# A change to a kernel

A Trainium2 kernel in raw Bass. Each change is traced through the code before it is run; then its result is given, and at the end why.

## The inputs

From the reference program:

~~~python
D_MODEL = 1024
BATCH = 1
SEQ = 2048
DEPTH = 1
EPS = 1e-6
HEAD_DIM = 64
GLA_HEADS = 4
GLA_DK = 48
GLA_DV = 96
GLA_WIDTH = GLA_HEADS * GLA_DV
GLA_GATE_RANK = 16
GLA_GATE_TEMP = 16.0
GLA_CHUNK = 64
LRU_WIDTH = 256
LRU_BLOCKS = 8
LRU_BLOCK = LRU_WIDTH // LRU_BLOCKS
LRU_C = 8.0
LRU_CONV = 4
SWA_HEADS = 6
SWA_WIDTH = SWA_HEADS * HEAD_DIM
DILATED_PATTERNS = ((128, 1), (512, 4), (2048, 16))
SWA_BLOCK = 128
ROPE_THETA = 500000.0
ROPE_DIM = HEAD_DIM // 4
MIX_WIDTH = GLA_WIDTH + LRU_WIDTH + SWA_WIDTH
FFN_DIM = 2816
FFN_CONV = 3
IN_SPLITS = (GLA_HEADS * GLA_DK, GLA_HEADS * GLA_DK, GLA_WIDTH, GLA_WIDTH, GLA_GATE_RANK,
             LRU_WIDTH, LRU_WIDTH, SWA_WIDTH, SWA_WIDTH, SWA_WIDTH)
IN_COLS = sum(IN_SPLITS)
kernel_name = 'hymba_style_gla_rglru_dilated_swa_trunk'
_drawn_inputs = setup_inputs
def setup_inputs(seed: int = 0) -> dict:
    key = jax.random.key(seed)
    ks = jax.random.split(key, 22)
    a0 = jax.random.uniform(ks[12], (DEPTH, LRU_WIDTH), jnp.float32, minval=0.9, maxval=0.999)
    a_base = a0 ** (1.0 / LRU_C)
    lru_lambda = jnp.log(a_base) - jnp.log1p(-a_base)
    return {
        'x': jax.random.normal(ks[0], (BATCH, SEQ, D_MODEL), jnp.float32),
        'norm_mix': _gain(ks[1], (DEPTH, D_MODEL)),
        'w_in': _normal(ks[2], (DEPTH, D_MODEL, IN_COLS), D_MODEL ** -0.5),
        'gla_w_gate': _normal(ks[3], (DEPTH, GLA_GATE_RANK, GLA_HEADS * GLA_DK), GLA_GATE_RANK ** -0.5),
        'gla_b_gate': _normal(ks[4], (DEPTH, GLA_HEADS * GLA_DK), 0.1),
        'gla_norm': _gain(ks[5], (DEPTH, GLA_DV)),
        'lru_conv_w': _normal(ks[6], (DEPTH, LRU_CONV, LRU_WIDTH), LRU_CONV ** -0.5),
        'lru_conv_b': _normal(ks[7], (DEPTH, LRU_WIDTH), 0.02),
        'lru_w_a': _normal(ks[8], (DEPTH, LRU_BLOCKS, LRU_BLOCK, LRU_BLOCK), LRU_BLOCK ** -0.5),
        'lru_b_a': _normal(ks[9], (DEPTH, LRU_WIDTH), 0.1),
        'lru_w_x': _normal(ks[10], (DEPTH, LRU_BLOCKS, LRU_BLOCK, LRU_BLOCK), LRU_BLOCK ** -0.5),
        'lru_b_x': _normal(ks[11], (DEPTH, LRU_WIDTH), 0.1),
        'lru_lambda': lru_lambda,
        'lru_norm': _gain(ks[13], (DEPTH, LRU_WIDTH)),
        'swa_norm': _gain(ks[14], (DEPTH, SWA_WIDTH)),
        'w_out': _normal(ks[15], (DEPTH, MIX_WIDTH, D_MODEL), MIX_WIDTH ** -0.5),
        'norm_ffn': _gain(ks[16], (DEPTH, D_MODEL)),
        'ffn_w_up': _normal(ks[17], (DEPTH, D_MODEL, 2 * FFN_DIM), D_MODEL ** -0.5),
        'ffn_conv_w': _normal(ks[18], (DEPTH, FFN_CONV, 2 * FFN_DIM), FFN_CONV ** -0.5),
        'ffn_conv_b': _normal(ks[19], (DEPTH, 2 * FFN_DIM), 0.02),
        'ffn_w_down': _normal(ks[20], (DEPTH, FFN_DIM, D_MODEL), FFN_DIM ** -0.5),
        'norm_final': _gain(ks[21], (D_MODEL,)),
    }
def setup_inputs(seed=0):
    import zlib
    import numpy as np
    out = dict(_drawn_inputs(seed))
    spreads = {}
    factors = {'gla_b_gate': 4.209, 'lru_b_a': 5.98, 'lru_b_x': 4.622, 'ffn_conv_b': 4.633}
    for name, (base, spread) in spreads.items():
        noise = np.random.default_rng([zlib.crc32(name.encode()), seed]).standard_normal(out[name].shape)
        drawn = base * np.exp(spread * noise) if base else spread * noise
        out[name] = __import__('jax').numpy.asarray(drawn.astype(out[name].dtype))
    for name, factor in factors.items():
        out[name] = (out[name] * factor).astype(out[name].dtype)
    return out
~~~

## The kernel

This version passes the check below. Parts that the changes do not touch are left out, as marked.

~~~python
from contextlib import ExitStack
import numpy as np
import concourse.bass as bass
# ... lines 4 to 10 stand in the diff
P = 128
D = 1024
KT = D // P
S = 2048
# ... lines 15 to 18 left out
TILES = 23
# ... lines 20 to 32 left out
def input_projection(nc, x_t, norm_gain, w_tiles, proj_t):
    with ExitStack() as ctx:
        used = []
        ctx.callback(free_semaphores, nc, used)
        def sb(name, shape, dt=F32):
            return ctx.enter_context(nc.sbuf_tensor("ip_" + name, shape, dt))
# ... lines 39 to 93 left out
        def _(sp):
# ... lines 95 to 109 left out
            def store_first(n):
                sp.wait_ge(bank_free, 8 + n + 1)
                sp.dma_start(proj_t[n % 2][:, blk(n // 2)], staged[:, n % 2, :]).then_inc(stored[n % 2], 16)
            def store_tile(t):
                for b in range(BLOCKS):
                    sp.wait_ge(bank_free, BLOCKS * t + (8 + b + 1))
                    sp.dma_start(proj_t[t][:, blk(b)], staged[:, b % 2, :]).then_inc(stored[b % 2], 16)
# ... lines 117 to 155 left out
        def _(act):
            def weights_high(t, p, multiplied):
# ... lines 158 to 160 left out
                act.activation(w_hi[:, p, :, :], w_raw[:, :, :], ACT.Copy).then_inc(w_hi_ready, 1)
            def high(b):
                if b == 0:
                    act.wait_ge(x_first_loaded, 16)
                for k in range(KT):
                    if k == (KT // 2 if b == 0 else 0):
                        act.wait_ge(x_loaded[b % 2], 16 * (b // 2 + 1))
                    act.activation(x_hi[:, k, blk(b)], x_in[:, b % 2, k, :], ACT.Copy).then_inc(hi_ready, 1)
# ... lines 169 to 174 left out
            def root(b):
                act.wait_ge(sum_done, b + 1)
                act.activation(rstd[:, blk(b)], banks[SUM_BANK[b]][:, :], ACT.Sqrt, bias=eps[:, :],
                               scale=1.0 / D).then_inc(std_ready, 1)
# ... lines 179 to 198 left out
        def _(dve):
# ... lines 200 to 215 left out
            def drain(n, bank, b, use):
                dve.wait_ge(product_done, n + 1)
                dve.wait_ge(stored[bank % 2], 16 * (use + 1))
                dve.tensor_tensor(staged[:, bank % 2, :], banks[bank][:, :], rstd[:, blk(b)], ALU.mult).then_inc(bank_free, 1)
# ... lines 220 to 245 left out
        def _(pe):
            pe.wait_ge(consts_ready, 2)
            def project(n, bank, p, b):
                pe.wait_ge(bank_free, n + 1)
                product(pe, banks[bank][:, :],
                        [w_hi[:, p, k, :] for k in range(KT)], [w_lo[:, p, k, :] for k in range(KT)],
                        [x_hi[:, k, blk(b)] for k in range(KT)], [x_lo[:, k, blk(b)] for k in range(KT)],
                        (x_ready,) if isinstance(n, int) and n == 0 else None).then_inc(product_done, 1)
# ... lines 254 to 284 left out
            with pe.Fori(0, TURNS) as i:
                tile(2 * i + 3, 1)
                tile(2 * i + 4, 0)
HEADS = 6
HD = 64
GROUPS = HEADS // 2
DILATIONS = (1, 4, 16)
SPAN = 128
PAIRED = 32
SINGLE = 16
OW = HD + 1
ROW = HEADS * (OW + 1)
NEG = HEADS * OW
def attention_blocks():
    for pat, dil in enumerate(DILATIONS):
# ... lines 300 to 306 stand in the diff
        def sb(name, shape, dt=F32):
            return ctx.enter_context(nc.sbuf_tensor("at_" + name, shape, dt))
        def sem(name):
            used.append(nc.alloc_semaphore("at_" + name))
            return used[-1]
# ... lines 312 to 337 stand in the diff
        rotated = sem("rotated")
        times_cos = sem("times_cos")
        times_sin = sem("times_sin")
        roped = sem("roped")
        staged = sem("staged")
        q_staged = sem("q_staged")
        scores_ready = sem("scores_ready")
        max_ready = sem("max_ready")
        probs_ready = sem("probs_ready")
# ... lines 347 to 350 left out
        v_ready = sem("v_ready")
        o_done = sem("o_done")
        o_ready = sem("o_ready")
        stored = [sem(f"stored{i}") for i in range(2)]
        block = ctx.enter_context(nc.Block())
        blocks = list(attention_blocks())
        @block.sync
# ... lines 358 to 370 stand in the diff
                first = dil * SPAN * b + r
                rows = o_scratch[pat, first:first + dil * (SPAN - 1) + 1:dil, :]
                sp.wait_ge(o_ready, 2 * j + 6)
                sp.dma_start(rows, o_sb[:, j % 2, :]).then_inc(stored[j % 2], 16)
            for p in range(2):
                sp.wait_ge(stored[p], 16 * len(blocks) // 2)
# ... lines 377 to 382 stand in the diff
        def _(pool):
            pool.wait_ge(rope_in, 32)
            for a, loaded in enumerate((q_in, k_in)):
                pool.wait_ge(loaded, 16)
                with pool.Fori(0, BLOCKS // 2) as i:
# ... lines 388 to 394 left out
            for j, (pat, r, b) in enumerate(blocks):
                dil = DILATIONS[pat]
                first = dil * SPAN * b + r
# ... lines 398 to 400 left out
                if pat < 2:
                    prev = first - dil * SPAN if b else first
                    pool.tensor_copy(k_s[:, j % 2, :, 0:SPAN], tokens(1, prev, dil)).then_inc(staged, 1)
                    pool.tensor_copy(k_s[:, j % 2, :, SPAN:2 * SPAN], tokens(1, first, dil)).then_inc(staged, 1)
                else:
                    pool.tensor_copy(k_s[:, j % 2, :, 0:SPAN], tokens(1, first, dil)).then_inc(staged, 1)
                pool.tensor_copy(v_s[:, j % 2, :, :], tokens(2, first, dil)).then_inc(staged, 1)
        def staged_after(j, wide):
            return 3 * j + 3 if wide else 2 * j + (2 + PAIRED)
        @block.scalar
        def _(act):
            def neg_at(slot, hh, g):
                return neg[:, slot, 2 * g + hh:2 * g + hh + 1]
            def exps(j, slot, wide, g, fresh):
                width = (2 if wide else 1) * SPAN
                act.wait_ge(max_ready, GROUPS * j + (g + 1))
# ... lines 417 to 424 stand in the diff
                act.wait_ge(pt_done, GROUPS * j + 2)
                if not fresh:
                    act.wait_ge(o_done, j)
                act.activation(probs_t[:, 1, 0:n], t_bank[(slot + 1) % 2][:, 0:n], ACT.Copy).then_inc(pt_odd, 1)
# ... lines 429 to 445 stand in the diff
            for j in range(len(blocks)):
                wide = j < PAIRED
                if j == PAIRED:
                    turned_odd(j - 1, 1, True, False)
                for g in range(GROUPS):
                    exps(j, j % 2, wide, g, j == 0)
                    if g == 1 and j and j != PAIRED:
                        turned_odd(j - 1, 1 - j % 2, wide, j == 1)
                take_values(j)
                if j + 2 < len(blocks):
                    stage_queries(j + 2)
            turned_odd(PAIRED + SINGLE - 1, 1, False, False)
        @block.vector
        def _(dve):
            dve.sem_inc(o_ready, 4)
            dve.sem_inc(roped, 2)
            dve.sem_inc(times_sin, 2)
            for slot in range(2):
                dve.memset(v_tok[:, slot, :, :], 1.0).then_inc(v_ready, 1)
            dve.wait_ge(rope_in, 32)
            for a in range(2):
                with dve.Fori(0, BLOCKS // 2) as i:
                    for m in range(2 * GROUPS):
# ... lines 469 to 472 left out
                        dve.tensor_tensor(rope_s[:, m % 2, :], s_bank[m % 2][:, :], cos_sin[:, 1, at], ALU.mult).then_inc(times_sin, 1)
                        dve.wait_ge(times_sin, n + 3)
                        dve.wait_ge(times_cos, n + 1)
                        dve.tensor_tensor(qkv[:, a, m % GROUPS, at], rope_c[:, m % 2, :], rope_s[:, m % 2, :],
# ... lines 477 to 486 stand in the diff
                if not fresh:
                    dve.wait_ge(o_done, j)
                dve.tensor_copy(probs_t[:, g, 0:n], t_bank[(slot + g) % 2][:, 0:n]).then_inc(pt_even, 1)
            def take_sums(j, slot, uses):
                if uses is not None:
                    dve.wait_ge(stored[slot], uses)
                dve.wait_ge(o_done, j + 1)
                dve.tensor_copy(o_sb[:, slot, 0:NEG], o_bank[slot][:, 0:NEG]).then_inc(o_ready, 1)
                dve.wait_ge(max_ready, GROUPS * (j + 1))
                dve.tensor_copy(o_sb[:, slot, NEG:ROW], neg[:, slot, :]).then_inc(o_ready, 1)
            def start(j, slot, wide):
                for g in range(GROUPS):
                    if g == 0 and j:
                        dve.wait_ge(o_ready, 2 * j + 2)
                    maxima(j, slot, wide, g)
            def body(j, slot, wide, uses, last_fresh=False):
                if not last_fresh:
                    dve.wait_ge(o_ready, 2 * j + 2)
                maxima(j, slot, wide, 0)
                turned_even(j - 1, 1 - slot, wide, 0, last_fresh)
                maxima(j, slot, wide, 1)
                turned_even(j - 1, 1 - slot, wide, 2, last_fresh)
                maxima(j, slot, wide, 2)
                take_sums(j - 1, 1 - slot, uses)
            def finish(j, slot, wide):
                turned_even(j, slot, wide, 0, False)
# ... lines 513 to 531 stand in the diff
            pe.wait_ge(rope_in, 32)
            for a, loaded in enumerate((q_in, k_in)):
                pe.wait_ge(loaded, 16)
                with pe.Fori(0, BLOCKS // 2) as i:
                    for m in range(2 * GROUPS):
# ... lines 537 to 566 stand in the diff
                if g == 2:
                    pe.wait_ge(pt_even, 2 * j + 1)
                elif not fresh:
                    pe.wait_ge(pt_odd, j) if g == 0 else pe.wait_ge(pt_even, 2 * j)
                for c in range(4 if wide else 2):
                    ins = pe.transpose(t_bank[(slot + g) % 2][:, c * SPAN:(c + 1) * SPAN],
                                       probs[:, g, c * SPAN:(c + 1) * SPAN], idf[:, :])
                ins.then_inc(pt_done, 1)
            def sums(j, slot, wide, g):
                if g == 1:
                    pe.wait_ge(pt_odd, j + 1)
                else:
                    pe.wait_ge(pt_even, 2 * j + (1 if g == 0 else 2))
                if g == 0:
                    pe.wait_ge(v_ready, j + 3)
                    pe.wait_ge(o_ready, 2 * j + 1)
                for hh in range(2):
                    h = 2 * g + hh
                    out = o_bank[slot][:, h * OW:(h + 1) * OW]
                    if wide:
                        pe.matmul(out, probs_t[:, g, 2 * hh * SPAN:(2 * hh + 1) * SPAN], v_tok[:, 1 - slot, h, :], start=True, stop=False)
                        ins = pe.matmul(out, probs_t[:, g, (2 * hh + 1) * SPAN:(2 * hh + 2) * SPAN], v_tok[:, slot, h, :], start=False, stop=True)
                    else:
                        ins = pe.matmul(out, probs_t[:, g, hh * SPAN:(hh + 1) * SPAN], v_tok[:, slot, h, :], start=True, stop=True)
                if g == GROUPS - 1:
                    ins.then_inc(o_done, 1)
            def body(j, slot, wide, last_fresh=False):
                scores(j, slot, wide, 0, False)
                turn_probs(j - 1, 1 - slot, wide, 0, last_fresh)
                scores(j, slot, wide, 1, False)
                turn_probs(j - 1, 1 - slot, wide, 1, last_fresh)
                sums(j - 1, 1 - slot, wide, 0)
                turn_probs(j - 1, 1 - slot, wide, 2, last_fresh)
                scores(j, slot, wide, 2, False)
                sums(j - 1, 1 - slot, wide, 1)
                turn_v(j, slot, wide)
                sums(j - 1, 1 - slot, wide, 2)
            def start(j, slot, wide, fresh):
                for g in range(GROUPS):
                    scores(j, slot, wide, g, fresh)
                turn_v(j, slot, wide)
            def finish(j, slot, wide):
                for g in range(GROUPS):
                    turn_probs(j, slot, wide, g, False)
                    if g:
                        sums(j, slot, wide, g - 1)
# ... lines 613 to 627 stand in the diff
DV = 96
GP = GH // 2
CH = 128
# ... lines 631 to 634 left out
AW = GH * DV
def gated_linear_attention(nc, proj_t, gate_w, gate_b, chunk_starts, causal, ident, norm_gain, mix_t):
    with ExitStack() as ctx:
        used = []
        ctx.callback(free_semaphores, nc, used)
        def sb(name, shape, dt=F32):
            return ctx.enter_context(nc.sbuf_tensor("gl_" + name, shape, dt))
# ... lines 642 to 651 left out
        keep = sb("keep", [P, 2, CH], mybir.dt.uint32)
        idf = sb("idf", [P, P])
# ... lines 654 to 670 left out
        v_tok = sb("v_tok", [P, 2, AW])
# ... lines 672 to 680 left out
        def bank(name):
            return ctx.enter_context(nc.psum_tensor("gl_bank_" + name, [P, NB], F32))
        z_bank, v_bank, k_bank, st_bank = bank("z"), bank("v"), bank("k"), bank("st")
        s_bank = [bank(f"s{i}") for i in range(2)]
        o_bank = [bank(f"o{i}") for i in range(2)]
        consts_in = sem("consts_in")
# ... lines 687 to 704 left out
        o_ready = sem("o_ready")
# ... lines 706 to 721 left out
        def _(sp):
            def load(n, p):
                at = bass.ds(n * NB, NB)
                sp.dma_start(low_rank[:, p, :], proj_t[T_AQ, GLR_ROW:GLR_ROW + RANK, at]).then_inc(low_rank_loaded[p], 16)
                sp.dma_start(q_in[:, p, :, :], proj_t[T_AQ:T_AQ + 2, :, at].rearrange("g p s -> p g s")).then_inc(loaded[p], 16)
                sp.dma_start(k_in[:, p, :, :], proj_t[T_AK:T_AK + 2, :, at].rearrange("g p s -> p g s")).then_inc(loaded[p], 16)
                sp.dma_start(v_in[:, p, :, :], proj_t[T_AV:T_AV + 3, :, at].rearrange("g p s -> p g s")).then_inc(loaded[p], 16)
            for dst, src in ((w_gate[:, :, :], gate_w), (b_gate[:, :], gate_b), (starts[:, :], chunk_starts),
                             (keep[:, :, :], causal), (idf[:, :], ident), (gain[:, :], norm_gain)):
                sp.dma_start(dst, src).then_inc(consts_in, 16)
# ... lines 732 to 734 left out
            sp.dma_start(gate_r[:, :, :], proj_t[T_AR:T_AR + 3].rearrange("g p s -> p g s")).then_inc(r_loaded, 16)
# ... lines 736 to 745 left out
        def _(pe):
            pe.wait_ge(consts_in, 16 * 6)
# ... lines 748 to 762 left out
            def inner(c, chunk, p):
                if c:
                    pe.wait_ge(scores_ready, c)
                for h in range(GH):
                    m, b = h // 2, h % 2
                    rows = slice(64 * b, 64 * b + DK)
# ... lines 769 to 785 left out
            def output(c, chunk, p):
                pe.wait_ge(scores_ready, c + 1)
                if c:
                    pe.wait_ge(o_ready, c)
# ... lines 790 to 820 left out
        def _(act):
            act.wait_ge(consts_in, 16 * 6)
            def gate(n):
                for m in range(GP):
# ... lines 825 to 828 left out
                    act.activation(z[:, m, :], z_bank[:, :], ACT.Identity, bias=b_gate[:, m:m + 1]).then_inc(z_copied, 1)
# ... lines 830 to 832 left out
                act.activation(z_abs[:, :, :], z_abs[:, :, :], ACT.Exp, scale=-1.0).then_inc(act_step, 1)
                act.wait_ge(act_step, 2 * n + 1)
                act.activation(z_abs[:, :, :], z_abs[:, :, :], ACT.Ln, bias=1.0).then_inc(act_step, 1)
            def exps(n):
# ... lines 837 to 841 left out
                act.activation(e_cum[:, n % 2, :, :], cum[:, :, :], ACT.Exp, scale=1.0 / TEMP).then_inc(exps_ready, 1)
                act.wait_ge(dve_step, PRE * n + 5)
                act.activation(e_mid[:, :, :], to_mid[:, :, :], ACT.Exp, scale=1.0 / TEMP).then_inc(exps_ready, 1)
                act.activation(e_mid_inv[:, :, :], to_mid[:, :, :], ACT.Exp, scale=-1.0 / TEMP).then_inc(exps_ready, 1)
                act.wait_ge(dve_step, PRE * n + 8)
                act.activation(to_end[:, :, :], to_end[:, :, :], ACT.Exp, scale=1.0 / TEMP).then_inc(exps_ready, 1)
                act.activation(to_border[:, :, :], to_border[:, :, :], ACT.Exp, scale=1.0 / TEMP).then_inc(exps_ready, 1)
            def tokens(c):
                act.wait_ge(turned, c + 1)
                if c >= 2:
                    act.wait_ge(o_done, c - 1)
                act.activation(v_tok[:, c % 2, :], v_bank[:, 0:AW], ACT.Copy)
                act.activation(k_tok[:, c % 2, :, :], k_bank[:, 0:GP * P].rearrange("p (m k) -> p m k", m=GP), ACT.Copy
                               ).then_inc(tok_ready, 1)
# ... lines 856 to 897 left out
        def _(dve):
# ... lines 899 to 929 left out
            def factors(n, p):
# ... lines 931 to 934 left out
                scale = DK ** -0.5
# ... lines 936 to 950 left out
            def mask(c):
# ... lines 952 to 1011 left out
LTAPS = 4
C_TAP, C_BIAS, C_BA, C_BX, C_LAM, C_NORM = 0, 4, 5, 6, 7, 8
def recurrent_and_patterns(nc, proj_t, consts, gate_w, o_scratch, ident, swa_gain, mix_t):
    TURNS = S // (2 * P)
    PATS = len(DILATIONS)
    CW = HEADS * HD
    with ExitStack() as ctx:
        used = []
        ctx.callback(free_semaphores, nc, used)
        def sb(name, shape, dt=F32):
            return ctx.enter_context(nc.sbuf_tensor(name, shape, dt))
# ... lines 1023 to 1039 left out
        rows = sb("cb_rows", [P, 2, PATS, 2, ROW])
        neg = sb("cb_neg", [P, PATS, S // P, HEADS])
# ... lines 1042 to 1051 left out
        idf = sb("cb_idf", [P, P])
# ... lines 1053 to 1145 left out
        def _(dve):
# ... lines 1147 to 1150 left out
            def log_weights():
                dve.wait_ge(neg_in, 16 * PATS)
                dve.tensor_tensor(low[:, :, :], neg[:, 0, :, :], neg[:, 1, :, :], ALU.min).then_inc(prepared, 1)
                dve.wait_ge(prepared, 1)
                dve.tensor_tensor(low[:, :, :], low[:, :, :], neg[:, 2, :, :], ALU.min).then_inc(prepared, 1)
                dve.wait_ge(prepared, 2)
                for a in range(PATS):
                    dve.tensor_tensor(weight[:, a, :, :], low[:, :, :], neg[:, a, :, :], ALU.subtract).then_inc(prepared, 1)
# ... lines 1159 to 1179 left out
            def sum_squares(i):
                dve.wait_ge(squared, i + 1)
                dve.tensor_reduce(ss[:, 2 * i:2 * i + 2], o_squares[:, i % 2, :, :], AX.X, ALU.add).then_inc(summed, 1)
            def conv(m):
                dve.wait_ge(last_tap_ready, m + 1)
                dve.wait_ge(x_loaded[m], 16)
                for t in range(LTAPS - 1):
                    if t:
                        dve.wait_ge(conv_step, (LTAPS - 1) * m + t)
                    dve.scalar_tensor_tensor(out=xc[:, m, :], in0=x_in[:, m, t:t + S], scalar=c[:, m, t:t + 1], in1=xc[:, m, :],
                                             op0=ALU.mult, op1=ALU.add).then_inc(conv_step, 1)
            def softplus():
# ... lines 1192 to 1194 left out
                dve.tensor_tensor(sp8[:, :, 1:2], sp8[:, :, 1:2], sp8[:, :, 2:3], ALU.add).then_inc(small, 1)
# ... lines 1196 to 1203 left out
            def recurrence(m):
# ... lines 1205 to 1208 left out
                dve.tensor_tensor_scan(xc[:, m, :], r[:, m, :], root[:, m, :], 0.0, ALU.mult, ALU.add).then_inc(h_ready, 1)
# ... lines 1210 to 1274 left out
        def _(act):
            act.wait_ge(lr_consts_in, 32)
            for m in range(LT):
                act.wait_ge(x_loaded[m], 16)
                act.activation(xc[:, m, :], x_in[:, m, LTAPS - 1:], ACT.Identity, bias=c[:, m, C_BIAS:C_BIAS + 1],
                               scale=c[:, m, LTAPS - 1:LTAPS]).then_inc(last_tap_ready, 1)
            act.activation(sp8[:, :, 0:1], c[:, :, C_LAM:C_LAM + 1], ACT.Abs).then_inc(small_act, 1)
            act.wait_ge(small_act, 1)
            act.activation(sp8[:, :, 0:1], sp8[:, :, 0:1], ACT.Exp, scale=-1.0).then_inc(small_act, 1)
            act.wait_ge(small_act, 2)
            act.activation(sp8[:, :, 1:2], sp8[:, :, 0:1], ACT.Ln, bias=1.0).then_inc(small_act, 1)
            act.wait_ge(prepared, 2 + PATS)
            act.activation(weight[:, :, :, :], weight[:, :, :, :], ACT.Exp).then_inc(weight_ready, 1)
            for m in range(LT):
                for s, (dst, bias) in enumerate(((r, C_BA), (i_x, C_BX))):
                    for b in range(BLOCKS):
                        n = (LT * m + s) * BLOCKS + b
                        act.wait_ge(gates_done, n + 1)
                        act.activation(dst[:, m, blk(b)], lr_banks[n % 2][:, :], ACT.Sigmoid,
                                       bias=c[:, m, bias:bias + 1]).then_inc(gates_ready, 1)
            act.wait_ge(small, 4)
            act.wait_ge(gates_ready, 4 * BLOCKS)
            for m in range(LT):
                act.activation(root[:, m, :], r[:, m, :], ACT.Tanh, scale=sp8[:, m, 2:3]).then_inc(tanh_ready, 1)
            for m in range(LT):
                act.wait_ge(tanh_ready, m + 1)
                act.activation(r[:, m, :], r[:, m, :], ACT.Exp, scale=sp8[:, m, 3:4]).then_inc(a_ready, 1)
# ... lines 1302 to 1312 left out
            for b in range(BLOCKS):
                act.wait_ge(sums_done, b + 1)
                act.activation(lr_rstd[:, blk(b)], lr_banks[b % 2][:, :], ACT.Sqrt, bias=eps[:, :], scale=1.0 / LW).then_inc(lr_std_ready, 1)
            act.wait_ge(summed, TURNS)
            act.activation(cb_rstd[:, :], ss[:, :], ACT.Sqrt, bias=eps[:, :], scale=1.0 / CW).then_inc(cb_std_ready, 1)
            act.wait_ge(cb_consts_in, 32)
            for b in range(BLOCKS):
# ... lines 1320 to 1322 left out
                for g in range(GROUPS):
                    act.activation(out[:, b % 2, g, :], cb_banks[GROUPS * (b % 2) + g][:, :], ACT.Copy, scale=gain[:, g:g + 1]
                                   ).then_inc(cb_out_ready, 1)
        @block.tensor
        def _(pe):
# ... lines 1328 to 1346 left out
            for t in range(S // P):
                b = t // 4
                pe.wait_ge(o_n_ready, t + 1)
                if b >= 2 and t % 4 == 0:
                    pe.wait_ge(cb_out_ready, GROUPS * (b - 1))
                for g in range(GROUPS):
# ... lines 1353 to 1360 stand in the diff
    rope = np.zeros((P, 2, S), np.float32)
    rope[:, 0] = 1.0
    rotate = np.zeros((P, P), np.float32)
    for head in range(2):
        lo = slice(head * HD, head * HD + rot // 2)
        hi = slice(head * HD + rot // 2, head * HD + rot)
        rope[lo, 0] = rope[hi, 0] = np.cos(angle)
        rope[lo, 1] = rope[hi, 1] = np.sin(angle)
        for d in range(rot // 2):
            rotate[hi.start + d, lo.start + d] = -1.0
# ... lines 1371 to 1387 stand in the diff
HALVES = 2
HALF = S // HALVES
HB = HALF // NB
TAPS = 3
# ... lines 1392 to 1396 left out
def output_projection(nc, mix_t, x_t, w_slabs, norm_gain, rstd, x2_t, h_t, origin):
    with ExitStack() as ctx:
        used = []
        ctx.callback(free_semaphores, nc, used)
        def sb(name, shape, dt=F32):
            return ctx.enter_context(nc.sbuf_tensor("op_" + name, shape, dt))
# ... lines 1403 to 1497 left out
        def _(act):
            def weights_high(n):
                act.wait_ge(w_loaded[n % 2], 16 * (n // 2 + 1))
                act.activation(w_hi[:, :, n * 2 * P:(n + 1) * 2 * P], w_raw[:, n % 2, :, :], ACT.Copy).then_inc(w_hi_ready, 1)
            def high(b, ks):
                if b >= 2 and ks[0] == 0:
                    act.wait_ge(product_done, KT * (b - 1))
                for k in ks:
                    n = KT * b + k
                    act.wait_ge(mix_loaded[n % RING], 16 * (n // RING + 1))
                    act.activation(mix_hi[:, b % 2, k, :], mix_in[:, n % RING, :], ACT.Copy).then_inc(mix_hi_ready, 1)
# ... lines 1509 to 1515 left out
            def root(b):
                act.wait_ge(sum_done, b + 1)
                act.activation(rstd[:, blk(b)], sum_bank[:, :], ACT.Sqrt, bias=eps[:, :], scale=1.0 / D).then_inc(std_ready, 1)
# ... lines 1519 to 1547 left out
        def _(dve):
# ... lines 1549 to 1596 left out
            for b in range(BLOCKS):
                dve.wait_ge(x_loaded[b % 2], 16 * (b // 2 + 1))
                for m in range(KT):
# ... lines 1600 to 1604 left out
                    dve.tensor_tensor(at, banks[n % 4][:, :], at, ALU.add).then_inc(added, 1)
# ... lines 1606 to 1644 left out
def conv_ffn(nc, x2_t, h_t, slabs, w_down, conv, gains, rstd, a_t, x3_t, out_t, origin):
    with ExitStack() as ctx:
        used = []
        ctx.callback(free_semaphores, nc, used)
        def sb(name, shape, dt=F32):
            return ctx.enter_context(nc.sbuf_tensor("ff_" + name, shape, dt))
# ... lines 1651 to 1659 left out
        def placed(name, shape, offset, dt=F32):
# ... lines 1661 to 1696 left out
        consts_in = sem("consts_in")
# ... lines 1698 to 1741 left out
        X, Y, Z, SUM = (0, 5), (1, 6), (2, 7), (3, 4)
# ... lines 1743 to 1971 left out
        def _(act):
# ... lines 1973 to 2006 left out
            def tap(half, g, a):
# ... lines 2008 to 2013 left out
                act.activation(y[:, a, :], u[:, a, TAPS - 1:], ACT.Identity, bias=conv_all[:, g, a, TAPS:TAPS + 1],
                               scale=conv_all[:, g, a, TAPS - 1:TAPS]).then_inc(gate_tapped if a else val_tapped, 1)
# ... lines 2016 to 2103 left out
        def _(dve):
# ... lines 2105 to 2148 left out
            def convolve(half, g, a):
# ... lines 2150 to 2157 left out
                for s, t in enumerate((1, 0)):
                    if s:
                        dve.wait_ge(done, 2 * G + 1)
                    dve.scalar_tensor_tensor(out=y[:, a, :], in0=u[:, a, t:t + HALF], scalar=conv_all[:, g, a, t:t + 1], in1=y[:, a, :],
                                             op0=ALU.mult, op1=ALU.add).then_inc(done, 1)
# ... lines 2163 to 2173 left out
            def drain(half, p):
                dve.wait_ge(x2d_in, 16 * (2 * half + p + 1))
                for i in range(8):
# ... lines 2177 to 2179 left out
                    dve.tensor_tensor(at, banks[i][:, :], at, ALU.add).then_inc(drained, 1)
# ... lines 2181 to 2241 left out
        def _(pe):
            pe.wait_ge(consts_ready, 2)
            def multiply(half, m):
# ... lines 2245 to 2247 left out
                o, bank, first = {"A00": (B00, X, True), "S1": (T1, Y, True), "S2": (T2, X, False), "A01": (B10, Z, True),
# ... lines 2249 to 2252 left out
                if half and g < 2 and first:
                    pe.wait_ge(drained, 8 * 2 * half - 8 + bank[g] + 1)
# ... lines 2255 to 2273 left out
            def down(half, n):
# ... lines 2275 to 2277 left out
                for i in range(8):
                    b, o = i // OC, i % OC
                    if k == 0 and p == 0:
                        last = PAIRS * (half + 1) - 1
                        pe.wait_ge(moved, 4 * last + 3 if i == X[1] else 4 * last + 4 if i == Y[1] else 4 * last + 1)
# ... lines 2283 to 2286 left out
                    cols = slice(o * P, (o + 1) * P)
# ... lines 2288 to 2303 left out
def mixer_constants():
    starts = np.ones((P, NB), np.float32)
    starts[:, ::CH] = 0.0
    j = np.arange(P)[:, None]
    i = np.arange(CH)[None, :]
    return {"starts": starts, "causal": np.ascontiguousarray(np.broadcast_to((i >= j)[:, None, :], (P, 2, CH))).astype(np.uint32)}
def program(nc, t, out_t):
    proj_t = nc.dram_tensor("proj_t", [TILES, P, S], F32, kind="Internal").ap()
    o_scratch = nc.dram_tensor("o_scratch", [len(DILATIONS), S, ROW], F32, kind="Internal").ap()
    mix_t = nc.dram_tensor("mix_t", [KT, P, S], F32, kind="Internal").ap()
    x2_t = nc.dram_tensor("x2_t", [P, KT, S], F32, kind="Internal").ap()
    h_t = nc.dram_tensor("h_t", [7, P, KH, NB], F32, kind="Internal").ap()
    a_t = nc.dram_tensor("a_t", [PAIRS, P, S], F32, kind="Internal").ap()
    x3_t = nc.dram_tensor("x3_t", [P, OC, S], F32, kind="Internal").ap()
# ... lines 2318 to 2324 stand in the diff
        rstd = ctx.enter_context(nc.sbuf_tensor("ffn_rstd", [P, S], F32))
        output_projection(nc, mix_t, t["x_t"], t["w_out"], t["gains"][:, 0, :], rstd, x2_t, h_t, FFN_ORIGIN)
        conv_ffn(nc, x2_t, h_t, t["slabs"], t["w_down"], t["conv"], t["gains"], rstd, a_t, x3_t, out_t, FFN_ORIGIN)
def pad_heads(w):
    out = np.zeros(w.shape[:-1] + (GP * P,), np.float32)
# ... lines 2330 to 2332 left out
def kernel(**inputs):
    import concourse.bacc as bacc
    from concourse.bass_utils import run_bass_kernel_spmd as run
    a = {k: np.asarray(v) for k, v in inputs.items()}
    flat = np.ascontiguousarray
# ... lines 2338 to 2340 left out
    sizes = (GH * DK, GH * DK, AW, AW, RANK, LW, LW, HEADS * HD, HEADS * HD, HEADS * HD)
    aq, ak, av, ar, glr, bg, bi, cq, ck, cv = np.split(a["w_in"][0], np.cumsum(sizes)[:-1], axis=1)
    aq = pad_heads(aq)
    aq[:, GLR_ROW:GLR_ROW + RANK] = glr
    w = np.concatenate([aq, pad_heads(ak), av, ar, bg, bi, cq, ck, cv], axis=1)
# ... lines 2346 to 2348 left out
    arrays["gla_norm"] = per_channel(np.tile(a["gla_norm"][0], GH))
    per = [a["lru_conv_w"][0][t] for t in range(LTAPS)] + [a[n][0] for n in ("lru_conv_b", "lru_b_a", "lru_b_x", "lru_lambda", "lru_norm")]
    arrays["lru"] = flat(np.stack(per).reshape(C_NORM + 1, LT, P).transpose(2, 1, 0))
    lru_w = np.zeros((P, LT, 2, P), np.float32)
    bs = a["lru_w_a"].shape[-1]
    for s, name in enumerate(("lru_w_a", "lru_w_x")):
# ... lines 2355 to 2364 left out
    conv = np.concatenate([a["ffn_conv_w"][0], a["ffn_conv_b"]])
    arrays["conv"] = flat(conv.reshape(TAPS + 1, 2, PAIRS, P).transpose(3, 2, 1, 0))
    arrays["gains"] = flat(np.stack([per_channel(a["norm_ffn"][0]), per_channel(a["norm_final"])], axis=1))
# ... lines 2368 to 2370 left out
    tensors = {k: nc.dram_tensor("in_" + k, v.shape, mybir.dt.from_np(v.dtype), kind="ExternalInput").ap() for k, v in arrays.items()}
# ... lines 2372 to 2375 left out
~~~

## The check

Each version is built for the chip and then run in the instruction-level simulator with its race detector on. The run must end, and the outputs must be finite and agree with the reference within bounds. A version can fail by a data race, a semaphore race, a deadlock, NaN or inf, wrong values, a read of memory that it has not written, or a refusal by the build. The simulator fills memory that was never written with NaN and refuses most reads of bytes that still belong to an earlier tile. The race detector takes semaphore waits and drains, with what follows from them, as order. Queue order serves between TensorE's matmuls and transposes, except in the row-tile case below; on another engine it does not order a compute instruction's write after an earlier compute instruction's read, whatever the distance. It also counts as data races, when nothing orders them, two engines on one PSUM bank and 32-partition quadrant, reads included; two matmuls from different row tiles of one tiling mode into one bank and quadrant; and two Pool instructions in which different Q7 cores both read or both write the same 16 partitions, the cores being counted from each operand's start partition. A wait on an engine's compute instruction covers its earlier compute instructions. Most reads of SBUF or PSUM bytes last written under another tensor's name are refused, padding included.

## Change 1, to the kernel above

~~~diff
--- before.py
+++ after.py
@@ -4,7 +4,6 @@
 from concourse import mybir
 F32 = mybir.dt.float32
 F32R = mybir.dt.float32r
-BF16 = mybir.dt.bfloat16
 ALU = mybir.AluOpType
 ACT = mybir.ActivationFunctionType
 AX = mybir.AxisListType
@@ -300,7 +299,7 @@
         for r in range(dil):
             for b in range(S // dil // SPAN):
                 yield pat, r, b
-def dilated_attention(nc, proj_t, rope, rotate, masks, ident, ident_bf, head_scales, o_scratch):
+def dilated_attention(nc, proj_t, rope, rotate, masks, ident, o_scratch):
     with ExitStack() as ctx:
         used = []
         ctx.callback(free_semaphores, nc, used)
@@ -312,26 +311,25 @@
         qkv = sb("qkv", [P, 3, GROUPS, S])
         cos_sin = sb("cos_sin", [P, 2, S])
         rot_w = sb("rot_w", [P, P])
-        mask = sb("mask", [P, PAIRED, 2 * SPAN], BF16)
+        mask = sb("mask", [P, 2, 2 * SPAN])
         idf = sb("idf", [P, P])
-        head_scale = sb("head_scale", [P, 2])
-        idb = sb("idb", [P, P], BF16)
         rope_c = sb("rope_c", [P, 2, NB])
         rope_s = sb("rope_s", [P, 2, NB])
-        q_s = sb("q_s", [P, 2, GROUPS, 2, SPAN])
+        q_s = sb("q_s", [P, 2, GROUPS, SPAN])
         k_s = sb("k_s", [P, 2, GROUPS, 2 * SPAN])
         v_s = sb("v_s", [P, 2, GROUPS, SPAN])
         v_tok = sb("v_tok", [P, 2, HEADS, OW])
+        masked = sb("masked", [P, GROUPS, 2, 2 * SPAN])
         probs = sb("probs", [P, GROUPS, 4 * SPAN])
         probs_t = sb("probs_t", [P, GROUPS, 4 * SPAN])
         neg = sb("neg", [P, 2, HEADS])
         o_sb = sb("o_sb", [P, 2, ROW])
         def bank(name):
             return ctx.enter_context(nc.psum_tensor("at_" + name, [P, NB], F32))
-        s_bank = [bank(f"s{i}") for i in range(GROUPS)]
+        s_bank = [bank(f"s{i}") for i in range(4)]
         t_bank = [bank(f"t{i}") for i in range(2)]
         o_bank = [bank(f"o{i}") for i in range(2)]
-        v_bank = bank("v")
+        v_at = [s_bank[1][:, 2 * SPAN:3 * SPAN], s_bank[1][:, 3 * SPAN:], s_bank[3][:, 2 * SPAN:3 * SPAN]]
         consts_in = sem("consts_in")
         rope_in = sem("rope_in")
         q_in, k_in, v_in = sem("q_in"), sem("k_in"), sem("v_in")
@@ -358,13 +356,11 @@
         def _(sp):
             sp.dma_start(rot_w[:, :], rotate).then_inc(rope_in, 16)
             sp.dma_start(cos_sin[:, :, :], rope).then_inc(rope_in, 16)
-            sp.dma_start(head_scale[:, :], head_scales).then_inc(consts_in, 16)
             for a, (t, loaded) in enumerate([(T_CQ, q_in), (T_CK, k_in), (T_CV, v_in)]):
                 if a:
                     sp.wait_ge((q_in, k_in)[a - 1], 16)
                 sp.dma_start(qkv[:, a, :, :], proj_t[t:t + GROUPS].rearrange("g p s -> p g s")).then_inc(loaded, 16)
             sp.dma_start(idf[:, :], ident).then_inc(consts_in, 16)
-            sp.dma_start(idb[:, :], ident_bf).then_inc(consts_in, 16)
             sp.dma_start(mask[:, :, :], masks).then_inc(consts_in, 16)
             for j, (pat, r, b) in enumerate(blocks):
                 dil = DILATIONS[pat]
@@ -377,6 +373,8 @@
         UNITS = GROUPS * BLOCKS
         def unit_at(i, m):
             return bass.ds(i * (2 * NB) + m // GROUPS * NB, NB)
+        def score_at(g, hh, width):
+            return s_bank[2 * hh + g // 2][:, g % 2 * 2 * SPAN:g % 2 * 2 * SPAN + width]
         def tokens(a, start, dil):
             return qkv[:, a, :, start:start + dil * (SPAN - 1) + 1:dil]
         @block.gpsimd
@@ -417,8 +415,8 @@
                 if not fresh:
                     act.wait_ge(pt_done, GROUPS * j + (g - 2))
                 for hh in range(2):
-                    ins = act.activation(probs[:, g, hh * width:(hh + 1) * width], s_bank[g][:, hh * width:(hh + 1) * width],
-                                         ACT.Exp, bias=neg_at(slot, hh, g))
+                    ins = act.activation(probs[:, g, hh * width:(hh + 1) * width], masked[:, g, hh, 0:width],
+                                         ACT.Exp, bias=neg_at(slot, hh, g), scale=-1.0)
                 ins.then_inc(probs_ready, 1)
             def turned_odd(j, slot, wide, fresh):
                 n = (4 if wide else 2) * SPAN
@@ -429,17 +427,15 @@
             def stage_queries(j):
                 pat, r, b = blocks[j]
                 dil = DILATIONS[pat]
-                for hh in range(2):
-                    act.activation(q_s[:, j % 2, :, hh, :], tokens(0, dil * SPAN * b + r, dil), ACT.Copy,
-                                   scale=head_scale[:, hh:hh + 1]).then_inc(q_staged, 1)
+                act.activation(q_s[:, j % 2, :, :], tokens(0, dil * SPAN * b + r, dil), ACT.Copy,
+                               scale=-HD ** -0.5).then_inc(q_staged, 1)
             def take_values(j):
                 act.wait_ge(vt_done, j + 1)
                 if j:
                     act.wait_ge(o_done, j)
-                act.activation(v_tok[:, j % 2, :, 0:HD], v_bank[:, 0:HEADS * HD].rearrange("p (h d) -> p h d", h=HEADS),
-                               ACT.Copy).then_inc(v_ready, 1)
+                act.activation(v_tok[:, j % 2, 0:4, 0:HD], s_bank[1][:, 2 * SPAN:].rearrange("p (h d) -> p h d", h=4), ACT.Copy)
+                act.activation(v_tok[:, j % 2, 4:, 0:HD], v_at[2].rearrange("p (h d) -> p h d", h=2), ACT.Copy).then_inc(v_ready, 1)
             act.wait_ge(v_ready, 2)
-            act.wait_ge(consts_in, 16 * 4)
             act.wait_ge(roped, 2 + 2 * UNITS)
             stage_queries(0)
             stage_queries(1)
@@ -477,10 +473,14 @@
                                           ALU.add).then_inc(roped, 1)
             def maxima(j, slot, wide, g):
                 width = (2 if wide else 1) * SPAN
+                at = mask[:, min(blocks[j][2], 1), :] if wide else mask[:, 0, SPAN:]
                 dve.wait_ge(scores_ready, GROUPS * j + (g + 1))
-                dve.tensor_reduce(neg[:, slot, 2 * g:2 * g + 2],
-                                  s_bank[g][:, 0:2 * width].rearrange("p (h k) -> p h k", h=2), AX.X, ALU.max,
-                                  negate=True).then_inc(max_ready, 1)
+                if j:
+                    dve.wait_ge(probs_ready, GROUPS * (j - 1) + (g + 1))
+                for hh in range(2):
+                    ins = dve.tensor_tensor_reduce(masked[:, g, hh, 0:width], score_at(g, hh, width), at, 1.0, 0.0, ALU.add, ALU.min,
+                                                   accum_out=neg[:, slot, 2 * g + hh:2 * g + hh + 1])
+                ins.then_inc(max_ready, 1)
             def turned_even(j, slot, wide, g, fresh):
                 n = (4 if wide else 2) * SPAN
                 dve.wait_ge(pt_done, GROUPS * j + (g + 1))
@@ -513,19 +513,14 @@
                 turned_even(j, slot, wide, 2, False)
                 take_sums(j, slot, 16 * (j // 2))
             dve.wait_ge(v_ready, 2)
+            dve.wait_ge(consts_in, 16 * 2)
             start(0, 0, True)
-            body(1, 1, True, None, True)
-            body(2, 0, True, None)
-            body(3, 1, True, 16)
-            with dve.Fori(0, PAIRED // 2 - 2) as i:
-                body(2 * i + 4, 0, True, 16 * (i + 1))
-                body(2 * i + 5, 1, True, 16 * (i + 2))
+            for j in range(1, PAIRED):
+                body(j, j % 2, True, 16 * ((j - 1) // 2) if j > 2 else None, j == 1)
             finish(PAIRED - 1, 1, True)
             start(PAIRED, 0, False)
-            body(PAIRED + 1, 1, False, 16 * (PAIRED // 2))
-            with dve.Fori(0, SINGLE // 2 - 1) as i:
-                body(2 * i + (PAIRED + 2), 0, False, 16 * (i + PAIRED // 2))
-                body(2 * i + (PAIRED + 3), 1, False, 16 * (i + (PAIRED // 2 + 1)))
+            for j in range(PAIRED + 1, PAIRED + SINGLE):
+                body(j, j % 2, False, 16 * ((j - 1) // 2))
             finish(PAIRED + SINGLE - 1, 1, False)
         @block.tensor
         def _(pe):
@@ -537,30 +532,23 @@
                         pe.wait_ge(times_sin, UNITS * a + 2 * GROUPS * i + (m + 1))
                         pe.matmul(s_bank[m % 2][:, :], rot_w[:, :], qkv[:, a, m % GROUPS, unit_at(i, m)],
                                   start=True, stop=True).then_inc(rotated, 1)
-            pe.wait_ge(consts_in, 16 * 4)
+            pe.wait_ge(consts_in, 16 * 2)
             pe.wait_ge(times_sin, 2 + 2 * UNITS)
             def turn_v(j, slot, wide):
                 pe.wait_ge(v_ready, j + 2)
                 for g in range(GROUPS):
-                    ins = pe.transpose(v_bank[:, g * SPAN:(g + 1) * SPAN], v_s[:, slot, g, :], idf[:, :])
+                    ins = pe.transpose(v_at[g], v_s[:, slot, g, :], idf[:, :])
                 ins.then_inc(vt_done, 1)
             def scores(j, slot, wide, g, fresh):
                 width = (2 if wide else 1) * SPAN
                 if g == 0:
                     pe.wait_ge(staged, staged_after(j, wide))
-                    pe.wait_ge(q_staged, 2 * j + 2)
+                    pe.wait_ge(q_staged, j + 1)
                 if not fresh:
-                    pe.wait_ge(probs_ready, GROUPS * j + (g - 2))
-                if wide:
-                    at = mask[:, bass.ds(j, 1), :] if not isinstance(j, int) else mask[:, j:j + 1, :]
-                else:
-                    at = mask[:, 1:2, SPAN:2 * SPAN]
+                    pe.wait_ge(max_ready, GROUPS * j + (g - 2))
                 for hh in range(2):
-                    pe.matmul(s_bank[g][:, hh * width:(hh + 1) * width], idb[:, :], at.rearrange("p o k -> p (o k)"),
-                              start=(hh == 0), stop=False, skip_group_check=True)
-                for hh in range(2):
-                    ins = pe.matmul(s_bank[g][:, hh * width:(hh + 1) * width], q_s[:, slot, g, hh, :],
-                                    k_s[:, slot, g, 0:width], start=False, stop=(hh == 1), skip_group_check=True)
+                    rows = slice(HD * hh, HD * (hh + 1))
+                    ins = pe.matmul(score_at(g, hh, width), q_s[rows, slot, g, :], k_s[rows, slot, g, 0:width], start=True, stop=True)
                 ins.then_inc(scores_ready, 1)
             def turn_probs(j, slot, wide, g, fresh):
                 pe.wait_ge(probs_ready, GROUPS * j + (g + 1))
@@ -613,15 +601,13 @@
                 sums(j, slot, wide, GROUPS - 1)
             start(0, 0, True, True)
             body(1, 1, True, True)
-            with pe.Fori(0, PAIRED // 2 - 1) as i:
-                body(2 * i + 2, 0, True)
-                body(2 * i + 3, 1, True)
+            for j in range(2, PAIRED):
+                body(j, j % 2, True)
             finish(PAIRED - 1, 1, True)
             start(PAIRED, 0, False, False)
             body(PAIRED + 1, 1, False)
-            with pe.Fori(0, SINGLE // 2 - 1) as i:
-                body(2 * i + (PAIRED + 2), 0, False)
-                body(2 * i + (PAIRED + 3), 1, False)
+            for j in range(PAIRED + 2, PAIRED + SINGLE):
+                body(j, j % 2, False)
             finish(PAIRED + SINGLE - 1, 1, False)
 GH = 4
 DK = 48
@@ -1353,8 +1339,6 @@
                     ins = pe.transpose(cb_banks[GROUPS * (b % 2) + g][:, (t % 4) * P:(t % 4 + 1) * P], o_n[:, t % 4, g * P:(g + 1) * P], idf[:, :])
                 ins.then_inc(turned, 1)
 def shape_constants():
-    def bf16_bits(v):
-        return (np.ascontiguousarray(v).view(np.uint32) >> 16).astype(np.uint16)
     rot = HD // 4
     inv = (np.float32(500000.0) ** (-np.arange(0, rot, 2, dtype=np.float32) / np.float32(rot))).astype(np.float32)
     angle = np.arange(S, dtype=np.float32)[None, :] * inv[:, None]
@@ -1371,17 +1355,11 @@
             rotate[lo.start + d, hi.start + d] = 1.0
     q = np.arange(SPAN)[:, None]
     k = np.arange(SPAN)[None, :]
-    masks = np.zeros((P, PAIRED, 2 * SPAN), np.float32)
-    for j, (pat, r, b) in enumerate(attention_blocks()):
-        if j < PAIRED:
-            masks[:, j, :SPAN] = np.where((k >= q) & (b > 0), 0.0, -1e30)
-            masks[:, j, SPAN:] = np.where(k <= q, 0.0, -1e30)
-    ident = np.eye(P, dtype=np.float32)
-    head_scales = np.zeros((P, 2), np.float32)
-    for head in range(2):
-        head_scales[head * HD:(head + 1) * HD, head] = HD ** -0.5
-    return {"head_scales": head_scales, "rope": rope, "rotate": rotate, "masks": bf16_bits(masks), "ident": ident,
-            "ident_bf": bf16_bits(ident)}
+    masks = np.zeros((P, 2, 2 * SPAN), np.float32)
+    for later in range(2):
+        masks[:, later, :SPAN] = np.where((k >= q) & (later > 0), 0.0, 1e30)
+        masks[:, later, SPAN:] = np.where(k <= q, 0.0, 1e30)
+    return {"rope": rope, "rotate": rotate, "masks": masks, "ident": np.eye(P, dtype=np.float32)}
 FFN = 2816
 PAIRS = FFN // P
 OUT_SLABS = KT // 2
@@ -2318,7 +2296,7 @@
     with ExitStack() as ctx:
         ctx.enter_context(nc.sbuf_tensor("pad_to_1k", [P, 224], F32))
         input_projection(nc, t["x_t"], t["norm_mix"], t["w_in"], proj_t)
-        dilated_attention(nc, proj_t, t["rope"], t["rotate"], t["masks"].bitcast(BF16), t["ident"], t["ident_bf"].bitcast(BF16), t["head_scales"], o_scratch)
+        dilated_attention(nc, proj_t, t["rope"], t["rotate"], t["masks"], t["ident"], o_scratch)
         gated_linear_attention(nc, proj_t, t["gla_w_gate"], t["gla_b_gate"], t["starts"], t["causal"], t["ident"], t["gla_norm"], mix_t)
         recurrent_and_patterns(nc, proj_t, t["lru"], t["lru_w"], o_scratch, t["ident"], t["swa_norm"], mix_t)
     with ExitStack() as ctx:
~~~

### Trace

**Step 1. The diff, hunk by hunk.**
- Constants: `BF16` goes. `dilated_attention` loses `ident_bf` and `head_scales`, and the call matches.
- SBUF: `mask` becomes `[P, 2, 256]` fp32. `head_scale` and `idb` go. `q_s` loses its head dimension. `masked [P, 3, 2, 256]` is new.
- PSUM: `s_bank` grows from 3 to 4 banks and `v_bank` goes. `v_at` places the turned values in `s_bank[1]` columns 256:384 and 384:512, and in `s_bank[3]` columns 256:384.
- SP: two constant DMAs go, so `consts_in` ends at 32.
- `score_at(g, hh, width)` selects bank `2*hh + g//2`, column `g%2*256`.
- ACT: `exps` reads `masked` with `scale=-1.0`. `stage_queries` makes one copy. `take_values` reads `s_bank[1]` and `s_bank[3]`.
- DVE: `maxima` becomes `tensor_tensor_reduce` into `masked`, with `neg` as accumulator. Fori loops are unrolled.
- PE: mask matmuls go, the two heads use 64-row slices, and the bank wait moves from `probs_ready` to `max_ready`. Loops are unrolled.
- Host: masks are rebuilt with +1e30.

**Step 2. Space.** `mask` falls from 32\*256\*2 = 16384 to 2048 bytes per partition and `q_s` from 6144 to 3072, while `masked` adds 6144. SBUF use shrinks. PSUM holds 4 + 2 + 2 = 8 banks, exactly the eight available.

**Step 3. Is the arithmetic right?** The query scale is -1/8, so PSUM holds -s. Adding 0 or 1e30 and taking the minimum gives `neg` = -max. The exponential computes exp(-(-s + mask) + neg) = exp(s - max). If the `0.0` argument also seeds the minimum, `neg` is min(0, -max), still a usable offset that the later combination shares. For `b == 0`, row 0 of the mask blocks the previous half and keeps the causal half. The narrow blocks use `mask[:, 0, SPAN:]`, the causal half, 128 wide. Values look right.

**Step 4. Are the operands legal?** `tensor_tensor_reduce` has one input in PSUM and one in SBUF, within the limit of one PSUM tensor input. Shapes agree: `masked[:, g, hh, 0:width]`, `score_at(g, hh, width)` and `at` are `[P, width]`, and the accumulator is `[P, 1]`. Both matmul slices start at row 0 or 64 on both operands. The `take_values` views are 256 columns as 4×64 and 128 as 2×64.

**Step 5. Do the row tiles collide?** Head 0 uses rows 0:64 and banks 0 and 1; head 1 uses rows 64:128 and banks 2 and 3. The two row tiles of the half-height mode never share a bank. Value transposes use all 128 rows, another tiling mode. Every score matmul has `start=True, stop=True`, so no partial sum in these banks can lose its bits.

**Step 6. Constants and counts.** SP posts `idf` and `mask`, 32 in all, and PE and DVE wait for `16 * 2`. ACT reads neither. `q_staged` rises once per block; for j = 0 the wait is 1, for j = 47 it is 48.

**Step 7. Are the reused SBUF buffers guarded?** `maxima(j, g)` waits `probs_ready >= 3(j-1)+g+1`, which is the exponential of block j-1 and the same g. For j = 1, g = 0 that is 1; for j = 32, g = 2 it is 96. `masked[:, g]` is therefore free. `neg[:, slot]` is covered by `o_ready >= 2j + 2`: with the initial 4, it means blocks through j-2 are copied out. `q_s` of block j+2 is staged after all `exps(j)`, which follow `max_ready` and so the scores of block j.

**Step 8. Can the waits lock?** `maxima(1, 0)` needs `exps(0, 0)`, which needs only `maxima(0, 0)`. PE `scores(1, 0)` waits `max_ready >= 1`, and `scores(1, 2)` waits 3, both from block 0. At the border, `scores(32, 0)` waits 94, first reached by `maxima(31, 0)`. No cycle appears in the printed lines.

**Step 9. Who shares a bank while scores are being produced?** `score_at(0, 0, 256)` is `s_bank[0][:, 0:256]` and `score_at(1, 0, 256)` is `s_bank[0][:, 256:512]`. In the old layout each g owned its bank. The first trip on PE is `start(0, 0, True, True)`: `scores` for g = 0, 1, 2 with `fresh` true, so `if not fresh: pe.wait_ge(max_ready, ...)` is skipped. For g = 1 no wait at all stands before the matmul. After g = 0, `scores_ready` is 1, and DVE passes `dve.wait_ge(scores_ready, GROUPS * j + (g + 1))` with 1 and reads `s_bank[0][:, 0:256]`. PE meanwhile writes `s_bank[0][:, 256:512]` on the same four quadrants. Head 1 repeats this in `s_bank[2]`.

Does anything order the pair? The read waits for g = 0's scores only, not for 2. PE waits for no DVE event between the two groups. The bytes are disjoint, but the PSUM page of the Trainium skill says that disjoint columns of one bank × quadrant still collide, and that the guard must be by bank. The pair is unordered.

**Step 10. Does the steady state repeat it?** Take j = 10. `scores(10, 1)` waits `max_ready >= 29`, i.e. `maxima(9, 1)`. The DVE read `maxima(10, 0)` raises it to 31, so it is not covered. Between them PE runs `turn_probs(9, 1, ..., 0)`, which waits `probs_ready >= 28` and `pt_odd >= 9`, events of blocks 9 and 8. Still unordered. The narrow start, `start(32, 0, False, False)`, is the same: g = 1 waits 95, while `maxima(32, 0)` makes 97.

**Step 11. The values' new place.** In `start(0, ...)`, `turn_v(0)` waits `v_ready >= 2`, met by the memsets, then writes `s_bank[1]` columns 256:512 while DVE may read `score_at(2, 0, 256)`, `s_bank[1]` columns 0:256, in `maxima(0, 2)`. No wait on `max_ready >= 3` precedes it. ACT's `take_values(0)` reads the same bank, but after `exps(0, 2)`, so that DVE read is finished. The `turn_v` pair is a second bank conflict of the same kind.

**Step 12. Weighing.** Arithmetic, space, counts and SBUF reuse hold. The first fault expected is the unordered PE write of `scores(0, 1)` against the DVE read of `maxima(0, 0)` in `s_bank[0]`, followed by the `turn_v` one. The race detector counts two engines on one bank and quadrant, so a data race is forecast. The remaining doubt is a builder refusal of the new DVE instruction, which no printed line suggests.

Verdict before the run: it fails with a data race (chance of passing: 5 in 100).

### Result

The version failed with a data race.

~~~text
PsumBankConflict: PSUM bank conflict (core 0): DVE READ(at_s0) and the earlier PE WRITE(at_s0) both use PSUM bank 0, partitions 0-31, and nothing orders them: the earlier instruction is PE instruction #2243 and engine DVE is only synchronized with PE instructions through #2242.
Prior Instruction I-4254 :  PE Matmult out=[dt.float32@at_s0_set+256:[[512, 128], [1, 256]]] in=[dt.float32@at_k_s_set+256:[[1536, 64], [1, 256]], dt.float32@at_q_s_set+128:[[768, 64], [1, 128]]] start_tensor_calc=True stop_tensor_calc=True tile_size=(64, 128) tile_position=(0, 0) 
Current Instruction I-2961 : DVE TENSOR_TENSOR_REDUCE_ADD_MIN wait:S[at_scores_ready]>=1 out=[dt.float32@at_masked_set:[[1536, 128], [1, 256]], dt.float32@at_neg_set:[[12, 128], [1, 1]]] in=[dt.float32@at_s0_set:[[512, 128], [1, 256]], dt.float32@at_mask_set:[[512, 128], [1, 256]], 0, 1] isa_opcode=174 verify=True op_name=TENSOR_TENSOR_REDUCE_ADD_MIN rd1_en=True subdim=0 shape=CustomDveShape.TTSS imm2=0.0 row=1 perf_max=0 stateful=False 
~~~

## Trying a fix

Step 9 found this pair: `scores(0, 1)` writes `at_s0` from column 256 as PE #2243, while `maxima(0, 0)` reads columns 0:256 knowing PE through #2242, after `at_scores_ready` >= 1. Reads must wait for both groups, rewrites for both reads; `turn_v` needs its own wait.

~~~diff
--- before.py
+++ after.py
@@ -475,5 +475,5 @@
                 width = (2 if wide else 1) * SPAN
                 at = mask[:, min(blocks[j][2], 1), :] if wide else mask[:, 0, SPAN:]
-                dve.wait_ge(scores_ready, GROUPS * j + (g + 1))
+                dve.wait_ge(scores_ready, GROUPS * j + max(g + 1, 2))
                 if j:
                     dve.wait_ge(probs_ready, GROUPS * (j - 1) + (g + 1))
@@ -537,4 +537,5 @@
             def turn_v(j, slot, wide):
                 pe.wait_ge(v_ready, j + 2)
+                pe.wait_ge(max_ready, GROUPS * (j + 1))
                 for g in range(GROUPS):
                     ins = pe.transpose(v_at[g], v_s[:, slot, g, :], idf[:, :])
@@ -546,5 +547,5 @@
                     pe.wait_ge(q_staged, j + 1)
                 if not fresh:
-                    pe.wait_ge(max_ready, GROUPS * j + (g - 2))
+                    pe.wait_ge(max_ready, GROUPS * j + max(g - 2, -1))
                 for hh in range(2):
                     rows = slice(HD * hh, HD * (hh + 1))
~~~

Groups 0 and 1 now alternate as one unit between PE and DVE in banks 0 and 2. In banks 1 and 3, `turn_v` follows `maxima(j, 2)`, and `sums(j - 1, ..., 0)` already waits for the value copy before `scores(j, 2)`. `scores(j, 1)` needs only block j-1's maxima, and the last score group precedes `turn_v`, so no cycle appears. The remaining risk is a hidden fault in the reducing instruction or left-out Pool waits. Chance of passing: 84 in 100.

The patched version passed the check.

The run confirms that the patched order ends without conflict or deadlock and with values in bounds; it was not run on a chip. This cures the fault and keeps the packed layout. It gives up reducing group 0 while PE makes group 1's scores, and turning values beside `maxima(j, 2)`. The old waits would let those accesses meet in one bank. The three hunks were tested together, so none is proven alone.

## Why change 1 failed

The deciding rule, from the PSUM page of the Trainium skill, is that two engines on one bank and quadrant conflict even at disjoint columns. Before the change each g had its own score bank and `v_bank` was separate, so a wait that covered the group's own scores was enough.

A chip can be harmed too: the same page measured `PSUM_COLLISION` and mostly wrong data in the colliding reads. Whether this pair overlaps in time there was not run.

The trace in hindsight. Steps 9 to 11 decided it and hold. For narrow blocks the counts agree: at j = 32, g = 1 the wait is 95 against 97 from `maxima(32, 0)`. The run stopped at block 0, so the steady-state pair and the `turn_v(0)` pair beside `maxima(0, 2)` rest on the code alone; the patched version orders both. There `scores(32, 0)` waits for 95, not step 8's 94, and `maxima(31, 1)` supplies it without a cycle. The doubt about a builder refusal is settled: `TENSOR_TENSOR_REDUCE_ADD_MIN` was built and reached. The arithmetic of step 3, which the failing version never finished, is borne out by the patched version, which leaves it unchanged.

To carry over. When a change packs tiles that had their own PSUM banks into shared ones, check for any two accesses by different engines to one bank and quadrant, reads against reads included, that one is ordered after the other, even if their columns are disjoint. Start with the first block, where a `fresh` flag may skip the wait.
